# A change to a kernel

A Trainium2 kernel in raw Bass. Each change is traced through the code before it is run; then its result is given, and at the end why.

## The inputs

From the reference program:

~~~python
D_MODEL = 1024
BATCH = 1
SEQ = 512
DEPTH = 1
HEAD_DIM = 128
HEADS_PER_GROUP = 4
ATTN_GROUPS = ((128, 1), (512, 4), (2048, 16))
N_ATTN_GROUPS = len(ATTN_GROUPS)
ATTN_HEADS = HEADS_PER_GROUP * N_ATTN_GROUPS
ATTN_QK_WIDTH = ATTN_HEADS * HEAD_DIM
ATTN_OUT_WIDTH = HEADS_PER_GROUP * HEAD_DIM
BLOCK = 128
ROPE_THETA = 500000.0
ROPE_DIM = HEAD_DIM // 4
SSM_WIDTH = 512
SSM_GROUP = 16
SSM_GROUPS = SSM_WIDTH // SSM_GROUP
SSM_STATE = 64
DT_MIN = 0.001
DT_MAX = 0.1
D_FF = -(-8 * D_MODEL // (3 * 256)) * 256
PLE_DIM = 256
EPS = 1e-6
IN_WIDTH = 3 * ATTN_QK_WIDTH + SSM_WIDTH + 2 * D_MODEL
D_RNN = 1280
RNN_BLOCK = 64
N_RNN_BLOCKS = D_RNN // RNN_BLOCK
CONV_WIDTH = 4
LRU_C = 8.0
N_HEADS_MLA = 16
QK_NOPE = 64
QK_ROPE = 32
V_HEAD = 64
Q_LORA = 384
KV_LORA = 256
ROPE_THETA_2 = 10000.0
Q_BLOCK = 128
D_FF_2 = 2816
FFN_CONV = 3
D_IN = D_RNN + Q_LORA + KV_LORA + QK_ROPE + 2 * D_MODEL
_drawn_inputs = setup_inputs
def setup_inputs(seed=0):
    out = dict(first_inputs(seed))
    for name, value in second_inputs(seed + 1).items():
        if name != "x":
            out[name + "_2"] = value
    return out
def setup_inputs(seed=0):
    import zlib
    import numpy as np
    out = dict(_drawn_inputs(seed))
    spreads = {}
    factors = {'g_mix': 4.196,
     'a_re': 64.0,
     'a_im': 3.316,
     'log_dt': 3.399,
     'b_re': 4.681,
     'b_im': 4.644,
     'c_re': 4.599,
     'c_im': 4.662,
     'b_ada_2': 3.9,
     'norm1_g_2': 8.0,
     'conv_b_2': 7.179,
     'b_gate_a_2': 64.0,
     'b_gate_x_2': 59.294,
     'q_norm_g_2': 8.0,
     'w_uq_2': 2.888,
     'kv_norm_g_2': 8.0,
     'norm2_g_2': 8.0,
     'ffn_conv_b_2': 34.467,
     'final_g_2': 7.57}
    for name, (base, spread) in spreads.items():
        noise = np.random.default_rng([zlib.crc32(name.encode()), seed]).standard_normal(out[name].shape)
        drawn = base * np.exp(spread * noise) if base else spread * noise
        out[name] = __import__('jax').numpy.asarray(drawn.astype(out[name].dtype))
    for name, factor in factors.items():
        out[name] = (out[name] * factor).astype(out[name].dtype)
    return out
~~~

## The kernel

This version passes the check below. Parts that the changes do not touch are left out, as marked.

~~~python
import math
from contextlib import ExitStack
import numpy as np
import concourse.bass as bass
from concourse import mybir
F32 = mybir.dt.float32
F32R = mybir.dt.float32r
BF16 = mybir.dt.bfloat16
I32 = mybir.dt.int32
ALU = mybir.AluOpType
ACT = mybir.ActivationFunctionType
AX = mybir.AxisListType.X
ADD, SUB, MUL, MAX, MIN = ALU.add, ALU.subtract, ALU.mult, ALU.max, ALU.min
# ... lines 14 to 25 left out
SMALL = [("g_mix", 8), ("g_ffn", 8), ("g_final", 8), ("n1", 8), ("n2", 8), ("gf2", 8), ("b_ada", 48),
# ... lines 27 to 39 left out
for _sem, _kinds in {
        "copied": "hi_a u_raw rb_sb bT ple lat grnn uv_a gmla rows_sb sel_r vn T y4 brep qn q_sb kn k_sb v_sb",
        "sigmoids": "gate gsig gb_s pg_s lru_r lru_i grnn_s gmla_s",
        "tables": "dt sin cos lru_z cr gelu rex",
        "lru_act": "lru_t lru_e lru_q",
        "angles": "lo_a ang ang1 ang2 rel wts lru_a mod pow bpad masks",
        "residual": "h_out h_fd h_pg h_o2 h_dn x2 fin",
        "gated": "ap ga_ev mg fu_ev pr_ev mg2_ev mg2 ua",
        "lru_dve": "lru_m lru_b lru_h conv krsh kr_set",
# ... lines 49 to 63 left out
    def sig(self, kind, *key, by=1):
        name = SHARED.get(kind, kind)
        n = self.total.get(name, 0) + by
        self.total[name] = n
        if (kind,) + key in self.value:
            raise ValueError(f"{kind} {key} twice")
        self.value[(kind,) + key] = n
        return self.sem(kind), by
    def at(self, kind, *key):
        if self.known is None:
            return self.sem(kind), 1
        return self.sem(kind), self.known[(kind,) + key]
# ... lines 76 to 84 left out
XG, RBS = [(22, 23), (24, 25), (26, 27), (28, 29), (67, 68), (69, 70), (71, 72), (73, 74)], 66
N1 = [(2 * k, 2 * k + 1) for k in range(8)]
U = range(16, 20)
RC1, RS1 = 20, 21
# ... lines 89 to 93 left out
QT, KT, VT, VN, PT_, PR = (51, 54), (52, 55), (53, 56), (57, 58), (61, 62), (59, 60)
# ... lines 95 to 101 left out
HS = range(34, 42)
# ... lines 103 to 109 left out
XC, XR, XX = range(0, 10), range(10, 20), range(20, 30)
YR = [(10 + i, 20 + i) for i in range(10)]
GW = range(67, 72)
LAT = range(42, 47)
QL, KL = [(49, 50), (30, 31), (72, 73)], [(32, 33), (47, 48)]
KR = 74
GRNN = HS
VS = [[42, 43, 44, 45], [46, 67, 68, 69]]
GMLA = range(0, 8)
YM = [(8 + j, 16 + j) for j in range(8)]
QM, KM, PM, PTM, RM = (24, 25), (26, 27), 34, (39, 40, 41), (28, 29)
GR2 = [70, 71, 75, 78, 79, 24, 25, 26]
ACTS2 = [(42 + 2 * m, 43 + 2 * m) for m in range(11)]
CG, CU = (64, 65, 66), (67, 68, 69)
WIDE = {CP: 3, CR: 2, WADA[0]: 2, WADA[1]: 2, WADA[2]: 2, PM: 5}
DIL = (1, 4, 16)
SCALE = 1.0 / math.sqrt(128.0)
SC2 = 1.0 / math.sqrt(96.0)
SHUF = list(range(16, 32)) + list(range(16))
def perm(ap, d):
    return ap if d == 1 else ap.rearrange("p (r l) -> p l r", r=d)
def nat(ap, d):
    return ap if d == 1 else ap.rearrange("p (l r) -> p l r", r=d)
def program(nc, blocks, wst, xT, pT, small, consts, pos1, pos2, cT, wadaT, bcmp, ccmp, gblk, spare, spare2, us, ys, out):
    ctx = ExitStack()
    with ctx:
# ... lines 136 to 156 left out
        B = [ctx.enter_context(nc.psum_tensor(f"bank{i}", [128, 512], F32))[:, :] for i in range(8)]
        counts = Counts(nc, ctx)
        sig, at = counts.sig, counts.at
        def now(kind):
            return counts.sem(kind), counts.total[kind]
        def F(i, n=1):
            return tf[i] if n == 1 else wide[i]
# ... lines 164 to 169 left out
        first, done = {}, {}
# ... lines 171 to 174 left out
        def on_pool(c):
            return first.get(("uq", 0), 10 ** 6) // CB <= c <= first.get(("pm", 2), 0) // CB
# ... lines 177 to 179 left out
        def prob(h, n):
            o = 1280 * (h % 2) + (1152, 896, 512, 0)[n]
            return wide[PM][:, o:o + (n + 1) * 128]
        def tensor(e):
            count = [0]
            def blk(name, k, m, bank, hi, lo, start, stop):
# ... lines 186 to 190 left out
                elif n % CB == 0 or n == 4:
# ... lines 192 to 199 left out
            def proj(name, m, bank, ops, ks=None, k0=0, need=None):
                for k in range(len(ops)) if ks is None else ks:
                    if need:
                        e.wait_ge(*at("oplo", need, k))
                    hi, lo = ops[k]
                    blk(name, k0 + k, m, bank, R(hi), R(lo), k == 0, k == len(ops) - 1)
            def proj2(a, ma, ba, b, mb, bb, ops, need, k0=0):
                for k in range(len(ops)):
                    proj(a, ma, ba, ops, [k], k0, need)
                    proj(b, mb, bb, ops, [k], k0)
# ... lines 210 to 226 left out
            def busy(bank, n):
                for _ in range(n):
                    e.matmul(bank[:, 128:256], ones[:, :], ones[:, :], start=True, stop=True)
            def spread(name, dg, bank):
                e.wait_ge(*at("dg", name))
                e.matmul(bank, ones[:, :], F(dg), start=True, stop=True).then_inc(*sig("rb", name))
            def turn(bank, tile, n, kind, *key):
                for c in range(n):
# ... lines 235 to 241 stand in the diff
                for j in range(4):
                    proj("in", 36 + j, B[4 + j], XG, [k])
                if k == 5:
                    total("n1", 59, B[2])
                if k == 6:
                    spread("n1", 60, B[3])
            def free_a(s):
                a, part = s // 3, s % 3
                if a < 12:
                    return at(("q_sb", "k_sb", "v_sb")[part], a)
                return at("gate", s - 36)
            def score(b, part):
# ... lines 254 to 262 left out
                elif b >= 3:
# ... lines 264 to 273 left out
            def values(b):
# ... lines 275 to 277 left out
                for n in range(4):
                    if g:
                        src, keys = p0[:, n * 128:(n + 1) * 128], [n]
                    elif n < 2:
# ... lines 282 to 284 left out
                    for x, kb in enumerate(keys):
                        ins = e.matmul(B[2][:, n * 128:(n + 1) * 128], vn[:, kb * 128:(kb + 1) * 128],
# ... lines 287 to 341 left out
            for a in range(17):
# ... lines 343 to 345 left out
                if not 0 <= j < 4:
                    phase = None
                for part in range(3):
                    s = 3 * a + part
                    m = part * 12 + a % 3 * 4 + a // 3 if a < 12 else 40 + s - 36
                    if a == 0 and part < 2:
# ... lines 352 to 359 stand in the diff
                        score(b, 1)
# ... lines 361 to 367 stand in the diff
                        if att:
                            e.wait_ge(*at("v_sb", b))
                            if b:
                                e.wait_ge(*at("pt0", b - 1))
                            else:
                                e.wait_ge(*at("u_raw", 3))
                            turn(B[4], VT[b % 2], 4, "vtr", b)
# ... lines 375 to 395 left out
            proj("in", 55, B[1], N1)
# ... lines 397 to 403 left out
            for m in range(2, 8):
                proj("ap", m, bank("ap", m), AT)
            for m in range(8):
                proj("gb", m, bank("gb_s", m), Y_OP, need=None if m else "y")
                proj("ga", m, bank("ga_ev", m), Y_OP)
            ba, bb = bank("h_out", 0), bank("h_out", 1)
            proj2("out", 0, ba, "out", 1, bb, N1, "mg")
            for m in range(2, 8):
                proj("out", m, bank("h_out", m), N1)
            for m in range(8):
                proj("pp", m, bank("ple", m), P_OP, need=None if m else "pl")
# ... lines 415 to 418 left out
            for hf in range(2):
                for m in range(11 * hf, 11 * hf + 11):
                    ba, bb = bank("silu", m), bank("fu_ev", m)
                    if m == 0:
                        proj2("fg", m, ba, "fu", m, bb, N1, "n2")
                    else:
                        proj("fg", m, ba, N1)
                        proj("fu", m, bb, N1)
                for k in range(11):
                    if k == 0:
                        ba, bb = bank("h_fd", hf, 0), bank("h_fd", hf, 1)
                    e.wait_ge(*at("oplo", "fa", 11 * hf + k))
                    proj("fd", (hf, 0), ba, ACTS, [k], 11 * hf)
                    proj("fd", (hf, 1), bb, ACTS, [k], 11 * hf)
                for m in range(2, 8):
                    proj("fd", (hf, m), bank("h_fd", hf, m), ACTS, k0=11 * hf)
            ba, bb = bank("pg_s", 0), bank("pg_s", 1)
            proj2("pg", 0, ba, "pg", 1, bb, N1, "h2")
            for m in range(2, 8):
                proj("pg", m, bank("pg_s", m), N1)
# ... lines 439 to 458 left out
            for m in range(2, 24):
                if m < 10:
                    b_ = bank("conv", m)
                elif m == 15:
# ... lines 463 to 465 left out
                proj("in2", m, b_, NN)
# ... lines 467 to 475 left out
            for hf in range(2):
                bs = [bank("uv_a" if j % 2 else "uv_v", hf, j) for j in range(4)]
                for k in range(2):
# ... lines 479 to 486 left out
                    if hf == 0:
                        e.wait_ge(*at("oplo", "kl", k))
                    hi, lo = KL[k]
                    for j in range(4):
                        js = slice(j * 128, (j + 1) * 128)
                        done["uv", (hf, j)] = n + j
                        e.matmul(bs[j], R(hi)[:, js], whi[:, o:o + 512], start=k == 0, stop=False)
                        e.matmul(bs[j], R(lo)[:, js], whi[:, o:o + 512], start=False, stop=False)
# ... lines 495 to 507 stand in the diff
                        e.wait_ge(*at("mshq", h - 1))
                proj("uq", h, B[0], QL, ks)
# ... lines 510 to 516 stand in the diff
            def fill(n):
                for f in range(fills[0], fills[0] + n):
                    if f % 8 == 0 and f < 64:
# ... lines 520 to 526 stand in the diff
            def mscore(h, n):
                bk, w = B[3 + (n + 1) % 2], (n + 1) * 128
                K = slice(0, 96) if h % 2 == 0 else slice(0, 128)
                if n == 3:
                    e.wait_ge(*at("kr_set"))
                    e.wait_ge(*at("mrope", h))
                    e.wait_ge(*at("km", h))
                if n >= 2:
# ... lines 535 to 541 stand in the diff
                         skip_group_check=True)
                e.matmul(bk[:, n * 128:w], identb[:, :], maskb[:, m_diag:m_diag + 128], start=False, stop=True,
                         skip_group_check=True).then_inc(*sig("msc", h, n))
            def mturn(h, kb):
# ... lines 546 to 551 stand in the diff
                for n in range(kb, 4):
                    ins = e.transpose(bk[:, n * 128:(n + 1) * 128], prob(h, n)[:, kb * 128:(kb + 1) * 128], ident[:, :])
                ins.then_inc(*sig("mtr", h, kb))
            def mtimes(h, kb):
                rows_ = slice(64 * (h % 2), 64 * (h % 2) + 64)
                c0 = kb * 128
                e.wait_ge(*at("mptv" if kb == 1 else "mpt", 4 * h + kb))
# ... lines 559 to 564 stand in the diff
                e.matmul(B[7][rows_, c0:512], F(VS[h // 8][kb])[:, vo:vo + 64], F(PTM[(4 * h + kb) % 3])[:, c0:512],
                         start=kb == 0, stop=True, skip_group_check=True).then_inc(*sig("mpv", h, kb))
            def side(h, x):
                if h % 2 == 0:
                    if x < 2:
                        up_k(h, [x])
                    elif x < 5:
                        up_q(h, [x - 2])
                    else:
                        fill(1)
                elif x < 3:
# ... lines 576 to 587 stand in the diff
                pms[0] += 1
                if f == 0:
                    e.wait_ge(*at("mshq", 15))
                    e.wait_ge(*at("km", 15))
                if f % 2 == 0:
                    e.wait_ge(*at("oplo", "ym", f // 2))
                proj("pm", f % 2, B[f % 2], YM, [f // 2])
            for h in range(16):
                def work(x):
                    if h < 14:
                        side(h + 2, x)
                    elif h == 14:
                        fill(1)
                if h < 15:
                    work(0)
                    mturn(h, 0)
                    mscore(h + 1, 3)
                    mscore(h + 1, 2)
# ... lines 606 to 608 left out
                    mscore(h + 1, 1)
                    work(2)
                    mscore(h + 1, 0)
# ... lines 612 to 649 left out
            freed[:] = [("gmla", 7), ("mexp", 15, 1), ("mg2_ev", 0), ("mg2_ev", 1)]
            for m in range(2, 8):
                proj("pm", m, bank2(m, "mg2_ev", m), YM)
            ba, bb = bank2(0, "h_o2", 0), bank2(1, "h_o2", 1)
            proj2("out2", 0, ba, "out2", 1, bb, NN, "mg2")
            for m in range(2, 8):
                proj("out2", m, bank2(m, "h_o2", m), NN)
# ... lines 657 to 663 left out
            for hf in range(2):
                for m in range(11 * hf, 11 * hf + 11):
                    ba, bb = bank2(p, "cv_g", m), bank2(p + 1, "cv_u", m)
                    p += 2
                    if m == 0:
                        proj2("up", m, ba, "up", 22 + m, bb, N1, "n3")
                    else:
                        proj("up", m, ba, N1)
                        proj("up", 22 + m, bb, N1)
                ba, bb = bank2(p, "h_dn", hf, 0), bank2(p + 1, "h_dn", hf, 1)
                for k in range(11):
                    e.wait_ge(*at("oplo", "ua", 11 * hf + k))
                    proj("dn", (hf, 0), ba, ACTS2, [k], 11 * hf)
                    proj("dn", (hf, 1), bb, ACTS2, [k], 11 * hf)
                for m in range(2, 8):
                    proj("dn", (hf, m), bank2(p + m, "h_dn", hf, m), ACTS2, k0=11 * hf)
# ... lines 680 to 685 left out
        def scalar(e):
            ready = [0]
            def prep(b):
                for c in range(ready[0], min(b // CB + 3, NCHUNK)):
                    e.wait_ge(*at("w%d" % (c % NRAW), c))
                    if c >= NHL:
                        e.wait_ge(*at("blk", CB * (c - NHL + 1) - 1))
                    e.activation(whi[:, c % NHL * W:(c % NHL + 1) * W], raw[:, c % NRAW * W:(c % NRAW + 1) * W],
                                 ACT.Copy).then_inc(*sig("hi", c))
                    ready[0] = c + 1
            def start_of(name, m):
                prep(first.get((name, m), 0))
# ... lines 698 to 705 left out
            for k in range(9):
# ... lines 707 to 713 left out
                if k == 3:
                    e.wait_ge(*at("ang", 0))
                    e.activation(F(PP)[:, 80:96], F(PP)[:, 48:64], ACT.Sin).then_inc(*sig("sin", 0))
                    e.wait_ge(*at("ang", 1))
                    e.activation(F(PP)[:, 96:112], F(PP)[:, 64:80], ACT.Sin).then_inc(*sig("cos", 0))
                if k in (2, 4, 6):
                    prep(4 * k - 2 * CB)
                if k:
                    square("n1", k - 1, F(X_RAW[k - 1]), 59, (60, 61))
            prep(3 * CB)
            def halves(name, n, w, ops):
                for k in range(n):
                    e.wait_ge(*at("w", name, k))
                    e.activation(R(ops[k][0]), F(w[k % len(w)]), ACT.Copy).then_inc(*sig("ophi", name, k))
                    if name == "n1":
                        if k in (1, 3, 4, 6):
                            u_raw((0, 0, None, 1, 2, None, 3)[k])
                        elif k in (2, 5):
                            prep((k // 3 + 4) * CB)
            def u_raw(j):
                e.wait_ge(*made("in", 36 + j))
# ... lines 735 to 748 stand in the diff
                if g:
                    parts = [(n, n * 128, 128) for n in range(4)]
                else:
                    parts = [[(0, 0, 128), (1, 128, 256)], [(2, 0, 256), (3, 256, 256)]][part]
                e.wait_ge(*at("neg", b, part))
                for n, o, w in parts:
                    c = ST_D + g * 16 + n * 4 + h
# ... lines 756 to 761 left out
            def rows(kind, g):
# ... lines 763 to 766 left out
                e.activation(nat(F(ROWS[kind][g])[0:4, :], d), src, ACT.Copy).then_inc(*sig("rows_sb", kind, g))
# ... lines 768 to 789 left out
            for a in range(17):
# ... lines 791 to 799 left out
                    start_of("in", 40 + 3 * (a - 12))
                if 2 <= a <= 13:
                    d = DIL[(a - 2) % 3]
                    e.wait_ge(*at("pv", a - 2))
                    src = B[2] if d == 1 else B[2].rearrange("p (r l) -> p l r", r=d)
                    e.activation(nat(F(O[(a - 2) % 3][(a - 2) // 3]), d), src, ACT.Copy).then_inc(*sig("o_sb", a - 2))
# ... lines 806 to 812 stand in the diff
                    ssm_y((a - 6) // 3)
                if a == 14:
                    for g in range(3):
                        e.wait_ge(*at("rel", g))
                        e.activation(F(ROWS[0][g])[0:4, :], F(ROWS[0][g])[0:4, :], ACT.Exp, scale=SCALE).then_inc(*sig("rex", g))
                if a == 16:
                    attn_hi(2)
                if a < 12:
# ... lines 821 to 826 left out
                    e.activation(perm(F(QT[a % 2]), d), nat(B[3 * a % 2], d), ACT.Copy).then_inc(*sig("q_sb", a))
# ... lines 828 to 847 left out
                    for y in range(4):
                        e.wait_ge(*at("gelu", y))
                        e.activation(R(Y_OP[y][0]), F(U[y]), ACT.Copy).then_inc(*sig("ophi", "y", y))
                    attn_hi(3)
                if a < 12:
                    start_of("in", 24 + m0)
# ... lines 854 to 859 stand in the diff
                if phase == 0:
                    ssm_b(j)
                    ssm_again(j)
                if phase == 1:
                    ssm_direct(j)
                if att:
# ... lines 866 to 888 left out
            for m in range(8):
                start_of("gb", m)
                if m:
                    e.wait_ge(*at("mg", m - 1))
                    e.activation(R(N1[m - 1][0]), F(GATE[m - 1]), ACT.Copy).then_inc(*sig("ophi", "mg", m - 1))
# ... lines 894 to 899 left out
            e.activation(R(N1[7][0]), F(GATE[7]), ACT.Copy).then_inc(*sig("ophi", "mg", 7))
# ... lines 901 to 914 left out
            halves("n2", 8, NORMED, N1)
            prep(first.get(("fg", 0), 0) + 8)
            e.wait_ge(*at("ang2", 0))
            e.activation(F(RS2), F(POS2), ACT.Sin).then_inc(*sig("sin", 2))
            e.wait_ge(*at("ang2", 1))
            e.activation(F(RC2), F(PART), ACT.Sin).then_inc(*sig("cos", 2))
            p = 0
            for hf in range(2):
                for m in range(11 * hf, 11 * hf + 11):
# ... lines 924 to 936 left out
                    if m >= 3:
                        e.wait_ge(*at("oplo", "fa", m - 3))
# ... lines 939 to 946 left out
                for m in range(8):
                    if m >= 2:
                        start_of("fd", (hf, m))
                    if hf:
                        e.wait_ge(*at("h_fd", 1, m))
                        e.activation(R(N1[m][0]), F(HS[m]), ACT.Copy).then_inc(*sig("ophi", "h2", m))
# ... lines 953 to 985 left out
            def lru_hi(i):
                e.wait_ge(*at("lru_h", i))
                e.activation(R(YR[i][0]), F(XC[i]), ACT.Copy).then_inc(*sig("ophi", "yr", i))
            for m in range(2, 24):
# ... lines 990 to 1000 left out
                if m >= 17:
# ... lines 1002 to 1006 left out
                    e.activation(F(GRNN[i]), B[i % 4], ACT.Copy).then_inc(*sig("grnn", i))
# ... lines 1008 to 1034 left out
            lru_hi(9)
            e.wait_ge(*made("in2", 23))
            e.activation(F(GRNN[7]), B[3], ACT.Copy).then_inc(*sig("grnn", 7))
            for hf in range(2):
                prep(first.get(("uv", hf), 0))
                for j in (1, 3):
                    e.wait_ge(*made("uv", (hf, j)))
# ... lines 1042 to 1049 stand in the diff
                e.wait_ge(*made("uq", h))
                if h >= 2:
                    e.wait_ge(*at("msc", h - 2, 0))
                e.activation(F(QM[h % 2]), B[0], ACT.Copy).then_inc(*sig("mq", h))
            def k_copy(h):
                e.wait_ge(*made("uk", h // 2))
                for x in (h, h + 1):
# ... lines 1057 to 1059 left out
                    e.activation(F(KM[x % 2])[rows_, :], B[1][rows_, :], ACT.Copy, scale=SC2).then_inc(*sig("km", x))
            def mexp(h, n):
                w = (n + 1) * 128
                z = 4 * (h % 4)
                e.wait_ge(*at("mmax", h, n))
                if n == 3 and h >= 2:
                    e.wait_ge(*at("mtr", h - 2, 3))
                if h == 0 and n == 3:
                    for k in range(3):
                        e.wait_ge(*at("sp%d" % k, 0))
                if h == 1 and n == 3:
                    for k in range(3, 5):
                        e.wait_ge(*at("sp%d" % k, 0))
                e.activation(prob(h, n), B[3 + (n + 1) % 2][:, 0:w], ACT.Exp, bias=stat[:, ST_MM + z + n:ST_MM + z + n + 1],
                             accum_out=stat[:, ST_MD + z + n:ST_MD + z + n + 1]).then_inc(*sig("mexp", h, n))
            def pt_copy(h, kb):
                p = 4 * h + kb
                c0 = kb * 128
                e.wait_ge(*at("mtr", h, kb))
# ... lines 1079 to 1084 left out
                e.activation(F(PTM[p % 3])[:, c0:512], B[5 + kb % 2][:, c0:512], ACT.Copy).then_inc(*sig("mpt", p))
            fills = [0]
            def fill(n):
                f0 = fills[0]
                fills[0] += n
                for m in range(8):
                    if f0 < 8 * m + 8 <= f0 + n:
                        e.wait_ge(*made("in2", 24 + m))
                        e.activation(F(GMLA[m]), B[2], ACT.Copy).then_inc(*sig("gmla", m))
# ... lines 1094 to 1113 stand in the diff
                if h < 15:
                    mexp(h + 1, 3)
                    mexp(h + 1, 2)
                    mexp(h + 1, 1)
                    if h % 2 == 1 and h < 14:
                        q_copy(h + 2)
                    mexp(h + 1, 0)
                    if h % 2 == 0 and h < 14:
                        k_copy(h + 2)
                pt_copy(h, 2)
                if h % 2 == 0 and h < 14:
                    q_copy(h + 2)
# ... lines 1126 to 1133 stand in the diff
                if m >= 2:
                    start_of("pm", m)
                e.wait_ge(*at("gmla", m))
                e.activation(F(GMLA[m]), F(GMLA[m]), ACT.Sigmoid).then_inc(*sig("gmla_s", m))
                if m:
                    e.wait_ge(*at("mg2", m - 1))
                    e.activation(R(NN[m - 1][0]), F(GMLA[m - 1]), ACT.Copy).then_inc(*sig("ophi", "mg2", m - 1))
# ... lines 1141 to 1150 left out
            for k in range(8):
                e.wait_ge(*at("w", "n3", k))
                e.activation(R(N1[k][0]), F(CU[k % 3]), ACT.Identity, bias=mod[:, 24 + k:25 + k]).then_inc(*sig("ophi", "n3", k))
            prep(first.get(("up", 0), 0) + 8)
            p = 0
            for hf in range(2):
                for m in range(11 * hf, 11 * hf + 11):
# ... lines 1158 to 1163 left out
                    if m >= 3:
                        e.wait_ge(*at("oplo", "ua", m - 3))
# ... lines 1166 to 1187 left out
        def vector(e):
            ready = [0]
            def prep(b):
                for c in range(ready[0], min(b // CB + 3, NCHUNK)):
                    ready[0] = c + 1
                    if not on_pool(c):
                        h = c % NHL * W
                        e.wait_ge(*at("hi", c))
                        e.tensor_tensor(wlo[:, h:h + W], raw[:, c % NRAW * W:(c % NRAW + 1) * W], whi[:, h:h + W].bitcast(F32),
                                        SUB).then_inc(*sig("lov", c))
            def start_of(name, m):
                prep(first.get((name, m), 0))
# ... lines 1200 to 1214 left out
            def low(name, k, src, hi, lo):
                e.wait_ge(*at("ophi", name, k))
                e.tensor_tensor(R(lo), src, R(hi).bitcast(F32), SUB).then_inc(*sig("oplo", name, k))
            def scaled(name, n, src, g, rb, w, ops, ahead=()):
                e.wait_ge(*at("rb", name))
                for k in range(n + 1):
                    if 3 <= k < n:
                        e.wait_ge(*at("oplo", name, k - 3))
# ... lines 1223 to 1229 left out
            def modulated(name, rb, w, ops, so, sh):
                for k in range(9):
                    if 3 <= k < 8:
                        e.wait_ge(*at("oplo", name, k - 3))
# ... lines 1234 to 1236 left out
                    if k:
                        hi, lo = ops[k - 1]
                        e.wait_ge(*at("ophi", name, k - 1))
                        e.scalar_tensor_tensor(out=R(lo), in0=F(w[(k - 1) % 3]), scalar=mod[:, sh + k - 1:sh + k],
                                               in1=R(hi).bitcast(F32), op0=ADD, op1=SUB).then_inc(*sig("oplo", name, k - 1))
# ... lines 1242 to 1254 left out
            dt, x_, e_, ang, tmp, sn, cs, mag, bre, bim, nr, den, zre, zim, u1, u2, _, _, nxt_r, nxt_i, mag4 = pv[:21]
# ... lines 1256 to 1259 left out
            for k in range(8):
                hi, lo = XG[k]
                e.wait_ge(*at("ophi", "xg", k))
                e.scalar_tensor_tensor(out=R(lo), in0=F(X_RAW[k]), scalar=col("g_mix", k), in1=R(hi).bitcast(F32), op0=MUL,
                                       op1=SUB).then_inc(*sig("oplo", "xg", k))
# ... lines 1265 to 1274 left out
                if k >= 2:
                    add_up("n1", k - 1, 59, (60, 61))
            add_up("n1", 7, 59, (60, 61))
            prep(2 * CB)
            variance("n1", B[2], 1024, ST_1)
            e.wait_ge(*at("pos1"))
            then(e.tensor_copy(F(RS1), F(43).bitcast(I32)))
            then(e.tensor_scalar(F(43), F(RS1), col("if1"), None, MUL))
            e.wait_ge(*at("ident"))
            diagonal("n1", ST_1, 60)
            prep(3 * CB)
            scaled("n1", 8, X_RAW, lambda k: col("g_mix", k), B[3], (62, 63, 65), N1, (3, 6))
            sincos("ang1", F(43), F(44))
# ... lines 1288 to 1291 left out
            e.wait_ge(*at("sin", 1))
            e.wait_ge(*at("cos", 1))
            then(e.tensor_scalar(F(RS1), F(RS1), col("sg1"), None, MUL))
            def decay():
# ... lines 1296 to 1302 left out
                for _ in range(8):
                    then(e.scalar_tensor_tensor(out=e_, in0=e_, scalar=2.0, in1=e_, op0=ADD, op1=MUL))
                then(e.tensor_scalar(mag, e_, 1.0, None, ADD))
                e.wait_ge(*at("sin", 0))
                e.wait_ge(*at("cos", 0))
# ... lines 1308 to 1353 left out
            def rope(a):
# ... lines 1355 to 1361 left out
                e.tensor_tensor(n, n, F(RC1)[0:64, :], MUL)
                then(e.tensor_tensor(w, w, F(RS1)[0:64, :], MUL))
                e.tensor_tensor(perm(F(QT[a % 2])[0:32, :], d), nat(n[0:32], d), nat(w[0:32], d), ADD).then_inc(*sig("ropeq", a))
                e.tensor_tensor(perm(F(KT[a % 2])[0:32, :], d), nat(n[32:64], d), nat(w[32:64], d), ADD).then_inc(
                    *sig("ropek", a))
            def top(b, part):
# ... lines 1368 to 1370 left out
                if g:
                    then(e.tensor_reduce(stat[:, ST_M + g * 16 + h:ST_M + g * 16 + 16:4], bank.rearrange("p (n c) -> p n c", n=4),
                                         AX, MAX))
                    n0, n1 = 0, 4
                else:
                    n0, n1 = 2 * part, 2 * part + 2
# ... lines 1377 to 1381 left out
                e.tensor_scalar(scl[:, 4 * (b % 2) + n0:4 * (b % 2) + n1], stat[:, c + 4 * n0:c + 4 * n1 - 3:4], -SCALE, None,
# ... lines 1383 to 1508 left out
            for m in range(8):
                start_of("gb", m)
                if m:
                    low("mg", m - 1, F(GATE[m - 1]), *N1[m - 1])
# ... lines 1513 to 1520 left out
            low("mg", 7, F(GATE[7]), *N1[7])
# ... lines 1522 to 1537 left out
            scaled("n2", 8, HS, lambda k: col("g_ffn", k), B[7], NORMED, N1)
# ... lines 1539 to 1546 left out
            def table3():
                e.wait_ge(*at("sin", 2))
                e.wait_ge(*at("cos", 2))
# ... lines 1550 to 1574 left out
            def modulation():
                e.wait_ge(*at("ada", 47))
                then(e.tensor_tensor(mod[:, :], F(PART)[:, 0:48], col("b_ada", 0, 48), ADD))
                e.scalar_tensor_tensor(out=scl[:, S_N1:S_N1 + 8], in0=mod[:, 8:16], scalar=1.0, in1=col("n1", 0, 8), op0=ADD, op1=MUL)
# ... lines 1579 to 1582 left out
            for hf in range(2):
                for m in range(11 * hf, 11 * hf + 11):
# ... lines 1585 to 1590 left out
                    elif m == 1:
# ... lines 1592 to 1608 left out
                for m in range(8):
                    if m >= 2:
                        start_of("fd", (hf, m))
                    if hf and m >= 2:
                        low("h2", m - 1, F(HS[m - 1]), *N1[m - 1])
                    e.wait_ge(*made("fd", (hf, m)))
                    e.tensor_tensor(F(HS[m]), F(HS[m]), B[(p + m) % 4], ADD).then_inc(*sig("h_fd", hf, m))
                    if hf and m == 0:
                        low("h2", 0, F(HS[0]), *N1[0])
# ... lines 1618 to 1620 left out
            low("h2", 7, F(HS[7]), *N1[7])
# ... lines 1622 to 1676 left out
            def rope_k():
# ... lines 1678 to 1682 left out
                then(e.tensor_tensor(F(KR), F(75), F(47), ADD))
# ... lines 1684 to 1688 left out
            for m in range(2, 24):
# ... lines 1690 to 1718 left out
                    for i in range(5):
                        lru_scan(i)
                if m == 20:
                    for i in range(5, 10):
                        lru_scan(i)
                if m == 21:
                    for k in range(2):
# ... lines 1726 to 1731 stand in the diff
            prep(first.get(("uv", 0), 0))
            for i in range(6, 9):
                low("yr", i, F(XC[i]), *YR[i])
            for hf in range(2):
                prep(first.get(("uv", hf), 0))
                for j in (0, 2):
                    e.wait_ge(*made("uv", (hf, j)))
                    e.tensor_copy(F(VS[hf][j]), B[j]).then_inc(*sig("uv_v", hf, j))
# ... lines 1740 to 1754 stand in the diff
                e.wait_ge(*at("mq", h))
                if h:
                    e.wait_ge(*at("mrope", h - 1))
                e.tensor_tensor(w1, B[0][rr, :], F(RC2)[rr, :], MUL)
                e.stream_shuffle(w2, B[0][rr, :], SHUF).then_inc(*sig("mshq", h))
                e.wait_ge(*at("mshq", h))
                then(e.tensor_tensor(w2, w2, F(RS2)[rr, :], MUL))
                e.tensor_tensor(F(QM[h % 2])[rr, :], w1, w2, ADD).then_inc(*sig("mrope", h))
# ... lines 1763 to 1767 left out
            def mnorm(h, n):
                c = ST_MD + 4 * (h % 4) + n
                e.wait_ge(*at("mexp", h, n))
                then(e.reciprocal(stat[:, c:c + 1], stat[:, c:c + 1]))
                e.tensor_scalar(prob(h, n), prob(h, n), stat[:, c:c + 1], None, MUL).then_inc(*sig("mnorm", h, n))
            def pt_copy(h):
                p = 4 * h + 1
                e.wait_ge(*at("mtr", h, 1))
                if p >= 3:
                    e.wait_ge(*at("mpv", (p - 3) // 4, (p - 3) % 4))
                else:
                    e.wait_ge(*at("sp6", 0))
                e.tensor_copy(F(PTM[p % 3])[:, 128:512], B[6][:, 128:512]).then_inc(*sig("mptv", p))
# ... lines 1781 to 1794 stand in the diff
                    ym_lo(h // 2 - 1)
                if h < 15:
                    mmax(h + 1, 3)
                    mmax(h + 1, 2)
                pt_copy(h)
                if h < 15:
# ... lines 1801 to 1810 left out
            for m in range(8):
# ... lines 1812 to 1819 left out
                e.tensor_tensor(F(GMLA[m]), F(GMLA[m]), F(GR2[m]), ADD).then_inc(*sig("mg2", m))
# ... lines 1821 to 1838 left out
            modulated("n3", B[7], CU, N1, S_N2, 24)
# ... lines 1840 to 1881 left out
        def gpsimd(e):
            ready = [0]
            def prep(b):
                for c in range(ready[0], min(b // CB + 3, NCHUNK)):
                    ready[0] = c + 1
                    if on_pool(c):
                        h = c % NHL * W
                        e.wait_ge(*at("hi", c))
                        e.tensor_tensor(wlo[:, h:h + W], raw[:, c % NRAW * W:(c % NRAW + 1) * W], whi[:, h:h + W].bitcast(F32),
                                        SUB).then_inc(*sig("log", c))
            def start_of(name, m):
                prep(first.get((name, m), 0))
# ... lines 1894 to 1932 left out
            root("n1", ST_1)
            e.wait_ge(*at("sin", 0))
            e.wait_ge(*at("cos", 0))
# ... lines 1936 to 1940 left out
            e.wait_ge(*at("rb_sb"))
            for j in range(4):
                e.wait_ge(*at("u_raw", j))
                e.tensor_tensor(F(U[j]), F(U[j]), F(RBS), MUL).then_inc(*sig("u", j))
# ... lines 1945 to 2076 left out
        def sync(e):
# ... lines 2078 to 2115 left out
            e.wait_ge(*at("sin", 1))
# ... lines 2117 to 2143 left out
            for m in range(48):
                if m >= 3:
# ... lines 2146 to 2148 left out
                    elif u < 26:
# ... lines 2150 to 2158 left out
            for k in range(8):
                until("in2", 3 + k)
                e.wait_ge(*at("x2", k))
                e.dma_start(spare[k], F(HS[k])).then_inc(*sig("h%d" % k, 1, by=16))
            for m in range(8):
                if m < 7:
                    until("pr", m + 1)
                e.wait_ge(*at("pr_ev", m))
                e.dma_start(spare2[m], F(GRNN[m])).then_inc(*sig("sp%d" % m, 0, by=16))
            until("uq", 8)
            for m in range(5):
                e.wait_ge(*at("sp%d" % m, 0))
                e.dma_start(F(GR2[m]), spare2[m]).then_inc(*sig("sp%d" % m, 1, by=16))
            until("pm", 2)
            e.wait_ge(*at("msc", 15, 0))
            for m in range(5, 8):
                e.wait_ge(*at("sp%d" % m, 0))
                e.dma_start(F(GR2[m]), spare2[m]).then_inc(*sig("sp%d" % m, 1, by=16))
            e.wait_ge(*at("mpv", 15, 3))
            for k in range(8):
                e.wait_ge(*at("h%d" % k, 1))
                e.dma_start(F(HS[k]), spare[k]).then_inc(*sig("h%d" % k, 2, by=16))
            chunks(NCHUNK)
            for k in range(8):
                e.wait_ge(*at("fin", k))
                e.dma_start(out[k], F(HS[k])).then_inc(*sig("io%d" % k, 1, by=16))
# ... lines 2185 to 2190 left out
        with nc.Block() as block:
            @block.tensor
            def _(e):
                tensor(e)
            @block.scalar
            def _(e):
                scalar(e)
            @block.vector
            def _(e):
                vector(e)
            @block.gpsimd
            def _(e):
                gpsimd(e)
            @block.sync
            def _(e):
# ... lines 2206 to 2209 left out
def lay_out(x):
# ... lines 2211 to 2214 left out
    parts = dict(
        g_mix=columns(x["g_mix"], 8), g_ffn=columns(x["g_ffn"], 8), g_final=columns(x["g_final"], 8),
        n1=columns(x["norm1_g_2"], 8), n2=columns(x["norm2_g_2"], 8), gf2=columns(x["final_g_2"], 8),
# ... lines 2218 to 2257 left out
def stream(x, blocks):
# ... lines 2259 to 2263 left out
    uq = x["w_uq_2"][0].reshape(384, 16, 96)
    uqp = np.zeros((384, 16, 128), f)
    uqp[:, 0::2, 0:96] = uq[:, 0::2]
    uqp[:, 1::2, 0:32] = uq[:, 1::2, 64:96]
    uqp[:, 1::2, 64:128] = uq[:, 1::2, 0:64]
    ukv = x["w_ukv_2"][0].reshape(256, 16, 128)
    ws = {"in": x["w_in"][0], "ap": x["w_attn_proj"][0], "ga": x["w_glu_a"][0], "gb": x["w_glu_b"][0],
          "out": x["w_out"][0], "fg": x["w_ffn_gate"][0], "fu": x["w_ffn_up"][0], "fd": x["w_ffn_down"][0],
          "pg": x["w_ple_gate"][0], "pp": x["w_ple_proj"][0], "in2": in2, "uq": uqp.reshape(384, 2048),
          "uk": ukv[:, :, :64].reshape(256, 1024), "uv": ukv[:, :, 64:].reshape(256, 1024),
          "pr": x["w_proj_rnn_2"][0], "pm": x["w_proj_mla_2"][0], "out2": x["w_out_2"][0],
# ... lines 2275 to 2298 left out
~~~

## The check

Each version is built for the chip and then run in the instruction-level simulator with its race detector on. The run must end, and the outputs must be finite and agree with the reference within bounds. A version can fail by a data race, a semaphore race, a deadlock, NaN or inf, wrong values, a read of memory that it has not written, or a refusal by the build. The simulator fills memory that was never written with NaN and refuses most reads of bytes that still belong to an earlier tile.

## Change 1, to the kernel above

~~~diff
--- before.py
+++ after.py
@@ -235,7 +235,7 @@
                     ins = e.transpose(bank[:, c * 128:(c + 1) * 128], F(tile)[:, c * 128:(c + 1) * 128], ident[:, :])
                 ins.then_inc(*sig(kind, *key))
             e.wait_ge(*at("ones"))
-            for _ in range(24):
+            for _ in range(14):
                 e.matmul(B[7][:, 0:128], ones[:, :], ones[:, :], start=True, stop=True)
             for k in range(8):
                 e.wait_ge(*at("oplo", "xg", k))
@@ -352,8 +352,12 @@
                         if part == 0:
                             proj2("in", 0, B[0], "in", 12, B[1], N1, "n1")
                         continue
-                    e.wait_ge(*free_a(s - 2))
-                    proj("in", m, B[s % 2], N1, range(4))
+                    if s == 2:
+                        e.wait_ge(*at("u_raw", 2))
+                    else:
+                        e.wait_ge(*free_a(s - 2))
+                    bank = B[6 if s == 2 else s % 2]
+                    proj("in", m, bank, N1, range(4))
                     if att and part == 0 and b:
                         score(b, 0)
                     if att and part == 1 and b % 3 == 0:
@@ -361,7 +365,7 @@
                     if att and part == 2 and b % 3 == 0:
                         e.wait_ge(*at("p", b, 1))
                         turn(B[3], PR[1], 4, "ptr1", b)
-                    proj("in", m, B[s % 2], N1, range(4, 8))
+                    proj("in", m, bank, N1, range(4, 8))
                     if part == 0:
                         if b == 0:
                             score(0, 0)
@@ -495,13 +499,13 @@
                         e.matmul(bs[j], R(hi)[:, js], wlo[:, o:o + 512], start=False, stop=k == 1).then_inc(*sig("blk", n + j))
             ba, bb = bank("pr_ev", 0), bank("pr_ev", 1)
             proj2("pr", 0, ba, "pr", 1, bb, YR, "yr")
-            for m in range(2, 8):
+            for m in range(2, 4):
                 proj("pr", m, bank("pr_ev", m), YR)
             fills = [0]
             def up_q(h, ks):
                 if ks[0] == 0:
                     if h == 0:
-                        e.wait_ge(*at("pr_ev", 4))
+                        e.wait_ge(*at("pr_ev", 0))
                         for k in range(3):
                             e.wait_ge(*at("oplo", "ql", k))
                     else:
@@ -510,7 +514,7 @@
             def up_k(h, ks):
                 if ks[0] == 0:
                     if h == 0:
-                        e.wait_ge(*at("pr_ev", 5))
+                        e.wait_ge(*at("pr_ev", 1))
                     else:
                         e.wait_ge(*at("km", h - 1))
                 proj("uk", h // 2, B[1], KL, ks)
@@ -520,7 +524,7 @@
                         if f:
                             e.wait_ge(*at("gmla", f // 8 - 1))
                         else:
-                            e.wait_ge(*at("pr_ev", 6))
+                            e.wait_ge(*at("pr_ev", 2))
                     if f < 64:
                         proj("in2", 24 + f // 8, B[2], NN, [f % 8])
                 fills[0] += n
@@ -535,7 +539,7 @@
                     if h:
                         e.wait_ge(*at("mexp", h - 1, n - 2))
                     elif n == 3:
-                        e.wait_ge(*at("pr_ev", 7))
+                        e.wait_ge(*at("pr_ev", 3))
                 else:
                     e.wait_ge(*at("mexp", h, n + 2))
                 e.matmul(bk[:, 0:w], F(QM[h % 2])[K, n * 128:(n + 1) * 128], F(KM[h % 2])[K, 0:w], start=True, stop=True,
@@ -546,6 +550,8 @@
                 bk = B[5 + kb % 2]
                 if kb == 0:
                     e.wait_ge(*at("mnorm", h, 0))
+                if h == 0 and kb < 2:
+                    e.wait_ge(*at("pr_ev", 6 - kb))
                 if h or kb >= 2:
                     p = 4 * h + kb - 2
                     e.wait_ge(*at("mptv" if p % 4 == 1 else "mpt", p))
@@ -559,6 +565,7 @@
                 if kb == 0 and h % 2 == 0 and h:
                     e.wait_ge(*at("oplo", "ym", h // 2 - 1))
                 if h == 0 and kb == 0:
+                    e.wait_ge(*at("pr_ev", 7))
                     e.wait_ge(*at("uv_v", 1, 2))
                     e.wait_ge(*at("uv_a", 1, 3))
                 vo = h % 8 * 64
@@ -576,12 +583,20 @@
                     up_q(h, [x])
                 else:
                     fill(1)
-            for x in range(8):
-                side(0, x)
-            for x in range(8):
-                side(1, x)
-                if x in (0, 2, 4, 6):
-                    mscore(0, 3 - x // 2)
+            proj("pr", 4, B[5], YR)
+            up_k(0, [0])
+            up_k(0, [1])
+            up_q(0, [0, 1, 2])
+            proj("pr", 5, B[6], YR)
+            mscore(0, 3)
+            mscore(0, 2)
+            e.wait_ge(*at("pr_ev", 4))
+            proj("pr", 6, B[5], YR, range(5))
+            mscore(0, 1)
+            proj("pr", 6, B[5], YR, range(5, 10))
+            mscore(0, 0)
+            up_q(1, [0, 1, 2])
+            proj("pr", 7, B[7], YR)
             pms = [0]
             def first_pm():
                 f = pms[0]
@@ -735,14 +750,14 @@
                 e.activation(F(U[j]).rearrange("p (r c) -> p c r", r=4), B[4 + j].rearrange("p (c r) -> p c r", r=4),
                              ACT.Copy).then_inc(*sig("u_raw", j))
             halves("n1", 8, (62, 63, 65), N1)
-            e.wait_ge(*at("oplo", "n1", 7))
-            e.activation(F(RBS).rearrange("p (r c) -> p c r", r=4), B[3].rearrange("p (c r) -> p c r", r=4),
-                         ACT.Copy).then_inc(*sig("rb_sb"))
-            prep(first.get(("in", 24), 0))
-            e.wait_ge(*at("ang1", 0))
-            e.activation(F(RS1), F(43), ACT.Sin).then_inc(*sig("sin", 1))
-            e.wait_ge(*at("ang1", 1))
-            e.activation(F(RC1), F(44), ACT.Sin).then_inc(*sig("cos", 1))
+            def rope_table():
+                e.wait_ge(*at("oplo", "n1", 7))
+                e.activation(F(RBS).rearrange("p (r c) -> p c r", r=4), B[3].rearrange("p (c r) -> p c r", r=4),
+                             ACT.Copy).then_inc(*sig("rb_sb"))
+                e.wait_ge(*at("ang1", 0))
+                e.activation(F(RS1), F(43), ACT.Sin).then_inc(*sig("sin", 1))
+                e.wait_ge(*at("ang1", 1))
+                e.activation(F(RC1), F(44), ACT.Sin).then_inc(*sig("cos", 1))
             def exps(b, part):
                 g = b % 3
                 h = b // 3
@@ -806,7 +821,7 @@
                 if 1 <= a <= 12:
                     d = DIL[b % 3]
                     e.wait_ge(*made("in", 24 + b % 3 * 4 + b // 3))
-                    e.activation(perm(F(VT[b % 2]), d), nat(B[(3 * b + 2) % 2], d), ACT.Copy).then_inc(*sig("v_sb", b))
+                    e.activation(perm(F(VT[b % 2]), d), nat(B[(3 * b + 2) % 2 if b else 6], d), ACT.Copy).then_inc(*sig("v_sb", b))
                 if a > 12:
                     gate(3 * (a - 12) - 1)
                 if a in (6, 9, 12, 15):
@@ -854,6 +869,8 @@
                     e.wait_ge(*made("in", 12 + m0))
                     e.activation(F(RN)[32:64, :], B[(3 * a + 1) % 2][0:32, :], ACT.Copy).then_inc(*sig("kn", a))
                     e.activation(perm(F(KT[a % 2]), d), nat(B[(3 * a + 1) % 2], d), ACT.Copy).then_inc(*sig("k_sb", a))
+                    if a == 0:
+                        rope_table()
                 else:
                     start_of("in", 42 + 3 * (a - 12))
                     gate(3 * (a - 12) + 1)
@@ -1042,8 +1059,10 @@
                     e.activation(F(VS[hf][j]), B[j], ACT.Copy).then_inc(*sig("uv_a", hf, j))
             prep(first.get(("pr", 0), 0) + 8)
             for m in range(8):
-                if m >= 2:
-                    start_of("pr", m)
+                if m == 4:
+                    start_of("pr", 2)
+                if m == 6:
+                    start_of("pr", 3)
                 e.wait_ge(*at("grnn", m))
                 e.activation(F(GRNN[m]), F(GRNN[m]), ACT.Sigmoid).then_inc(*sig("grnn_s", m))
             def q_copy(h):
@@ -1094,20 +1113,24 @@
             def ym_hi(j):
                 e.wait_ge(*at("mpv", 2 * j + 1, 3))
                 e.activation(R(YM[j][0]), B[7], ACT.Copy).then_inc(*sig("ophi", "ym", j))
+            start_of("pr", 4)
             start_of("uk", 0)
             k_copy(0)
             q_copy(0)
-            fill(3)
-            start_of("uq", 1)
+            start_of("pr", 5)
+            start_of("pr", 6)
             mexp(0, 3)
             mexp(0, 2)
+            mexp(0, 1)
+            start_of("uq", 1)
+            mexp(0, 0)
             q_copy(1)
-            mexp(0, 1)
-            mexp(0, 0)
-            fill(5)
+            start_of("pr", 7)
             for h in range(16):
                 if h < 14:
                     start_of("uk" if h % 2 == 0 else "uq", h // 2 + 1 if h % 2 == 0 else h + 2)
+                elif h == 14:
+                    start_of("in2", 31)
                 if h % 2 == 0 and h:
                     ym_hi(h // 2 - 1)
                 pt_copy(h, 0)
@@ -1126,8 +1149,8 @@
                 if h == 15:
                     prep(first.get(("pm", 0), 0))
                 pt_copy(h, 3)
-                if h < 14:
-                    fill(3 if h % 2 == 0 else 5)
+                if h < 15:
+                    fill(8 if h == 14 else 3 if h % 2 == 0 else 5)
             ym_hi(7)
             prep(first.get(("pm", 2), 0))
             for m in range(8):
@@ -1726,6 +1749,9 @@
                         low("kl", k, F(LAT[3 + k]), *KL[k])
                     for k in range(3):
                         low("ql", k, F(LAT[k]), *QL[k])
+                    e.tensor_scalar(F(KM[0])[64:96, :], F(KR)[64:96, :], SC2, None, MUL)
+                    e.tensor_scalar(F(KM[1])[0:32, :], F(KR)[0:32, :], SC2, None, MUL)
+                    e.memset(F(KM[1])[32:64, :], 0.0).then_inc(*sig("kr_set"))
                 if m >= 22:
                     for i in range((m - 22) * 3, (m - 21) * 3):
                         low("yr", i, F(XC[i]), *YR[i])
@@ -1740,15 +1766,15 @@
                 if hf == 0:
                     low("yr", 9, F(XC[9]), *YR[9])
             prep(first.get(("pr", 0), 0) + 8)
-            for m in range(8):
+            def pr_out(m):
                 if m >= 2:
                     start_of("pr", m)
                 e.wait_ge(*at("grnn_s", m))
                 e.wait_ge(*made("pr", m))
-                e.tensor_tensor(F(GRNN[m]), F(GRNN[m]), B[m % 4], MUL).then_inc(*sig("pr_ev", m))
-            e.tensor_scalar(F(KM[0])[64:96, :], F(KR)[64:96, :], SC2, None, MUL)
-            e.tensor_scalar(F(KM[1])[0:32, :], F(KR)[0:32, :], SC2, None, MUL)
-            e.memset(F(KM[1])[32:64, :], 0.0).then_inc(*sig("kr_set"))
+                e.tensor_tensor(F(GRNN[m]), F(GRNN[m]), B[(0, 1, 2, 3, 5, 6, 5, 7)[m]], MUL).then_inc(*sig("pr_ev", m))
+            for m in range(5):
+                pr_out(m)
+            start_of("uk", 0)
             def mrope(h):
                 rr = slice(64, 96) if h % 2 == 0 else slice(0, 32)
                 w1, w2 = F(RM[0])[rr, :], F(RM[1])[rr, :]
@@ -1781,14 +1807,17 @@
             def ym_lo(j):
                 low("ym", j, B[7], *YM[j])
             mrope(0)
+            pr_out(5)
             mmax(0, 3)
             mmax(0, 2)
             mnorm(0, 3)
             mmax(0, 1)
             mnorm(0, 2)
+            pr_out(6)
             mmax(0, 0)
             mnorm(0, 1)
             mrope(1)
+            pr_out(7)
             for h in range(16):
                 mnorm(h, 0)
                 if h % 2 == 0 and h:
~~~

### Trace

1. Hunks in order.
 - Warm-up matmuls on B[7]: 24 to 14.
 - `s == 2` of "in": bank B[6] instead of B[0], wait `u_raw 2`; a local `bank`.
 - The "pr" loop via `bank(...)` only for m 2, 3.
 - `up_q`, `up_k`, `fill`, `mscore` first waits: `pr_ev` 4, 5, 6, 7 become 0, 1, 2, 3.
 - `mturn(0, 0/1)` gains `pr_ev` 6, 5; `mtimes(0, 0)` gains `pr_ev 7`.
 - The `side(0)`/`side(1)` prologue becomes pr 4 (B[5]), uk 0, uq 0, pr 5 (B[6]), scores of head 0, pr 6 (B[5]), uq 1, pr 7 (B[7]); 8 fills go.
 - Scalar: `rope_table` moved after `k_sb 0`, one `prep` dropped; `v_sb 0` reads B[6]; preps and `mexp` reordered; `fill(8)` at h 14.
 - Vector: `kr_set` moved up to the "in2" loop; `pr_out(m)` with banks (0,1,2,3,5,6,5,7), interleaved with head 0.

2. B[6] for s == 2. `u_raw j` reads `B[4 + j]`, so `u_raw 2` is the reader of B[6], and the new wait covers it. The V copy selects 6 for b = 0, matching. At s = 4 `free_a(2)` is `v_sb 0`, which is later than `q_sb 0` on the scalar queue, so B[0] is free. Whether score(0, 0) touches B[6] before that is in lines 254 to 273, left out.

3. Does `bank = B[...]` hide the function `bank`? Every printed call comes after the loop over a. The definition is in left-out lines, possibly 397 to 403, where it would rebind the name. Open.

4. `rope_table`. It waits `oplo n1 7` and `ang1`, both issued by the vector engine before its `wait sin 1`. Scalar reaches it after the first Q and K copies, whose matmuls need n1 operands prepared by then. Weight chunks for blocks "in" 0 and 12 depend on CB and `ahead`, not fully printed. No cycle is seen in the printed lines.

5. Fill counts. PE: h 0..13 give side(2)..side(15), 7*3 + 7*5 = 56, then 8 at h 14: 64. Scalar: 56 + 8 = 64; `gmla 0` follows the fill(5) at h 1, `gmla 7` follows fill(8) at h 14. PE's f = 8 waits `gmla 0` at h = 2, f = 56 waits `gmla 6` at h = 14. These agree.

6. PSUM for late "pr". pr 4 writes B[5], `pr_out(4)` reads it, and PE waits `pr_ev 4` before pr 6 reuses B[5]. mturn(0, 0) uses B[5] after `pr_ev 6`; mturn(0, 1) uses B[6] after `pr_ev 5`; mtimes waits `pr_ev 7` for B[7]. mscore(0, 3) takes B[3] after `pr_ev 3`. The banks are consistent.

7. Progress of the prologue. mexp(0, 3) waits sp0 to sp2, fed by `pr_ev` 0 to 2, available early. mscore(0, 1) waits mexp(0, 3), mscore(0, 0) waits mexp(0, 2). Vector `pr_out(6)` comes before mmax(0, 0), and PE finishes pr 6 before mscore(0, 0). pr 7 follows uq 1, which needs `mshq 0`. No circle appears; the gpsimd preps are unseen.

8. SBUF tiles. The old prologue let attention for head 0 start only once all of "pr" had been read: `up_q(0)` waited `pr_ev 4`, and pr 0..7 all preceded uk and uq on PE. Now pr 5, 6, 7 follow uk 0 and uq 0. What do they read? `proj("pr", 5, B[6], YR)` reads R(hi) and R(lo) of `YR = [(10 + i, 20 + i) ...]`: the lo parts are tiles 20 to 29. And `QM, KM, ..., RM = (24, 25), (26, 27), ..., (28, 29)`. So QM[0] = 24 = lo of YR[4]; KM[0] = 26 = lo of YR[6]; KM[1] = 27 = lo of YR[7]; RM = lo of YR[8] and YR[9]. No hunk changes those tuples.

9. Is a writer of these tiles ordered after pr 5..7? Scalar `k_copy(0)` waits only `made("uk", 0)` in the printed lines, then writes `F(KM[x % 2])[rows_, :]`. uk 0 follows pr 4 but precedes pr 5. `q_copy(0)` waits `made("uq", 0)` and, for h < 2, nothing more, then writes all of `F(QM[0])` = tile 24. On PE pr 5 comes right after uq 0 with no wait besides weights, reading tile 24 at k = 4. The ACT write and the PE read are on independent engines and no semaphore joins them: the architecture page of the Trainium skill calls unsynced concurrent access to the same memory a hazard. `mrope(0)` likewise writes w1, w2 in tiles 28 and 29 after `mq 0`, while pr 5 reads them.

10. Could lines 1057 to 1059 hide a wait that saves `k_copy`? A wait there for pr 7 would not be survivable: mscore(0, 3) waits `km 0` and stands before pr 6 and pr 7 on PE. In any case `q_copy` is printed whole and `mq 0` has no such wait. So pr 6 and pr 7 certainly multiply overwritten lo tiles.

11. `kr_set` moved to m == 21. It writes KM[0][64:96], KM[1][0:32] and KM[1][32:64]. Later the vector engine runs `low("yr", i, F(XC[i]), *YR[i])` for i in 6..8, whose lo output is tile 26 for i = 6 and 27 for i = 7. Those rewrite the whole tiles, so the rotated key rows and the zero rows are lost before mscore reads `F(KM[...])[K, ...]`. Values would be wrong even without timing.

12. The rest: `mnorm(0, *)`, prob tiles 34 to 38 wait sp0 to sp4 before `mexp` of heads 0 and 1. PTM tile 40 = GRNN[6] waits sp6 in the vector copy; the scalar equivalents are left out.

13. Weighing. Two linked faults: the overlap of QM/KM/RM with the lo halves of YR, still read by pr 5 to 7, and the key rows clobbered by low("yr"). The second spoils values. The first is an unordered pair, q_copy(0) and mrope(0) against pr 5, present on every schedule, and the race detector should stop on it before outputs are compared. The forecast is a data race, with wrong values behind it.

Verdict before the run: it fails with a data race (chance of passing: 3 in 100).

### Result

The version failed with a data race.

~~~text
RaceCondition: Single-core race (core 0)
WRITE(tile26) without proper synchronization with prior op READ(tile26) which is DVE instruction #919, but this WRITE is only synchronized with DVE instructions through #911.
Prior Instruction I-13271 : DVE TensorScalarPtr wait:S[s_lru_pool]>=17 out=[dt.float32@tile6_set:[[512, 128], [1, 512]]] in=[dt.float32@tile16_set:[[512, 128], [1, 512]], 0, dt.float32@tile26_set:[[512, 128], [1, 512]]] op0=AluOpType.mult reverse0=False op1=AluOpType.add reverse1=False apply_transpose=False is_tensor_scalar_addr=False is_scalar_tensor_tensor=True is_tensor_tensor_scan=True negate_second_output=False  update:S[s_lru_dve]++1
Current Instruction I-13290 : DVE TensorScalarPtr out=[dt.float32@tile26_set+32768:[[512, 32], [1, 512]]] in=[dt.float32@tile74_set+32768:[[512, 32], [1, 512]], 0.10206207261596577] op0=AluOpType.mult reverse0=False op1=AluOpType.bypass reverse1=False apply_transpose=False is_tensor_scalar_addr=False is_scalar_tensor_tensor=False is_tensor_tensor_scan=False negate_second_output=False 
~~~

## Trying a fix

Steps 8, 9 and 11 already found the tile overlap; the message meets it one use earlier. Tile 26 is `XX[6]`, read by scan I-13271 (DVE #919), and I-13290 is the moved `KM[0][64:96]` write, ordered only through #911. Repair needs tiles outside YR and a later `kr_set`.

~~~diff
--- before.py
+++ after.py
@@ -116,8 +116,8 @@
 GRNN = HS
 VS = [[42, 43, 44, 45], [46, 67, 68, 69]]
-GMLA = range(0, 8)
+GMLA = (0, 1, 24, 25, 26, 27, 28, 29)
 YM = [(8 + j, 16 + j) for j in range(8)]
-QM, KM, PM, PTM, RM = (24, 25), (26, 27), 34, (39, 40, 41), (28, 29)
-GR2 = [70, 71, 75, 78, 79, 24, 25, 26]
+QM, KM, PM, PTM, RM = (2, 3), (4, 5), 34, (39, 40, 41), (6, 7)
+GR2 = [70, 71, 75, 78, 79, 2, 3, 4]
 ACTS2 = [(42 + 2 * m, 43 + 2 * m) for m in range(11)]
 CG, CU = (64, 65, 66), (67, 68, 69)
@@ -1750,7 +1750,4 @@
                     for k in range(3):
                         low("ql", k, F(LAT[k]), *QL[k])
-                    e.tensor_scalar(F(KM[0])[64:96, :], F(KR)[64:96, :], SC2, None, MUL)
-                    e.tensor_scalar(F(KM[1])[0:32, :], F(KR)[0:32, :], SC2, None, MUL)
-                    e.memset(F(KM[1])[32:64, :], 0.0).then_inc(*sig("kr_set"))
                 if m >= 22:
                     for i in range((m - 22) * 3, (m - 21) * 3):
@@ -1775,4 +1772,7 @@
             for m in range(5):
                 pr_out(m)
+            e.tensor_scalar(F(KM[0])[64:96, :], F(KR)[64:96, :], SC2, None, MUL)
+            e.tensor_scalar(F(KM[1])[0:32, :], F(KR)[0:32, :], SC2, None, MUL)
+            e.memset(F(KM[1])[32:64, :], 0.0).then_inc(*sig("kr_set"))
             start_of("uk", 0)
             def mrope(h):
~~~

Tiles 2 to 7 hold XC, whose last printed reads precede pr through `oplo yr`, so Q, K and rope scratch can use them while pr 5 to 7 read tiles 20 to 29. GMLA 2 to 7 move to 24 to 29, written from head 5 on. The late `kr_set` follows `pr_out(4)` and precedes no wait that it needs. Tile and semaphore totals do not grow. Left-out users of tiles 27 to 29 and left-out weight lookahead remain risks, so passing is somewhat likelier than failing. Chance of passing: 62 in 100.

The patched version passed the check.

The run confirms the cure in the simulator; the patched version was not run on a chip. The late "pr" still overlaps head 0's attention. Given up is the early `kr_set`. The first cause's "Repair needs ... a later `kr_set`" is false as a general need: it follows from putting `KM` on tiles 4 and 5, which are XC[4] and XC[5], tiles that `low("yr", i, ...)` still reads at `m == 23`. No run tested the hunks singly.

## Why change 1 failed

The deciding rule comes from the message: in this check a DVE write must be ordered by a wait, direct or through other engines, or an explicit drain, after an earlier DVE read of the same bytes. Before the change, `kr_set` followed all eight `made("pr", m)` waits, hence the scans and the last use of the yr lo tiles.

On a chip the named pair alone is unproven harm: the Trainium skill calls VectorE strict FIFO. The overlaps of steps 9 and 11 would still spoil values there.

The trace in hindsight. The forecast was right. Step 8 decided it by matching `KM` and `QM` to the lo half of `YR`. Step 11 reached the moved `kr_set` writes but looked only forward to `low("yr")`, missing the scan's earlier read of tile 26.

Step 13 is false in "The first is an unordered pair, q_copy(0) and mrope(0) against pr 5 ... the race detector should stop on it": the stop came on two DVE instructions, the scan and a write of step 11's `kr_set`. Its "Two linked faults" also leaves out the fault that the message names, the `kr_set` write against the scan's read. The pairs of step 9 were not reached.

Recounted and right: 56 + 8 = 64 fills; lo tiles 20 to 29; banks of step 6. The patched version has neither step 9's nor step 11's overlap. Its pass settles for the simulator the open doubts of steps 2, 3, 4, 7 and 12, which rested on left-out lines.

To carry over. When a write is moved earlier in a kernel with hand-numbered tiles, list every alias of its destination tile and check the earlier reads and writes of those bytes, and the later ones up to the last use of the moved value, against the new position, on the same engine too.
